# A change to a kernel

A Trainium2 kernel in raw Bass. Each change is traced through the code before it is run; then its result is given, and at the end why.

## The inputs

From the reference program:

~~~python
D_MODEL = 1024
BATCH = 1
SEQ = 512
DEPTH = 2
MLA_HEADS = 8
MLA_Q_LORA = 256
MLA_KV_LORA = 128
MLA_NOPE = 64
MLA_ROPE = 32
MLA_V = 64
SWA_HEADS = 8
SWA_KV_HEADS = 2
SWA_HEAD_DIM = 64
SWA_WINDOW = 128
SB_HEADS = 8
SB_HEAD_DIM = 64
D_FF = 4 * D_MODEL
BLOCK = 128
ROPE_THETA = 10000.0
EPS = 1e-6
N_BRANCHES = 3
MIX_A = MLA_HEADS * MLA_V
MIX_B = SWA_HEADS * SWA_HEAD_DIM
MIX_C = SB_HEADS * SB_HEAD_DIM
SPLIT_SIZES = (
    MLA_Q_LORA, MLA_KV_LORA, MLA_ROPE,
    SWA_HEADS * SWA_HEAD_DIM, SWA_KV_HEADS * SWA_HEAD_DIM, SWA_KV_HEADS * SWA_HEAD_DIM,
    SB_HEADS * SB_HEAD_DIM, SB_HEADS * SB_HEAD_DIM, SB_HEADS * SB_HEAD_DIM,
    N_BRANCHES * D_MODEL,
)
IN_WIDTH = sum(SPLIT_SIZES)
SPLIT_POINTS = [int(v) for v in np.cumsum(SPLIT_SIZES)[:-1]]
kernel_name = "hybrid_mla_swa_sinks_stickbreak_gated"
_drawn_inputs = setup_inputs
def setup_inputs(seed: int = 0) -> dict:
    key = jax.random.key(seed)
    ks = jax.random.split(key, 24)
    f32 = jnp.float32
    def dense(k, fan_in, fan_out):
        return jax.random.normal(k, (DEPTH, fan_in, fan_out), f32) * fan_in ** -0.5
    def gain(k, n):
        return 1.0 + 0.05 * jax.random.normal(k, (DEPTH, n), f32)
    x = jax.random.normal(ks[0], (BATCH, SEQ, D_MODEL), f32)
    start = jax.random.randint(ks[1], (BATCH, 1), 0, 1024, dtype=jnp.int32)
    positions = start + jnp.arange(SEQ, dtype=jnp.int32)[None, :]
    return {
        "x": x,
        "positions": positions,
        "g_mix_pre": gain(ks[2], D_MODEL),
        "w_in": dense(ks[3], D_MODEL, IN_WIDTH),
        "b_gate": 0.02 * jax.random.normal(ks[4], (DEPTH, N_BRANCHES * D_MODEL), f32),
        "g_q_lat": gain(ks[5], MLA_Q_LORA),
        "g_kv_lat": gain(ks[6], MLA_KV_LORA),
        "w_uq": dense(ks[7], MLA_Q_LORA, MLA_HEADS * (MLA_NOPE + MLA_ROPE)),
        "w_ukv": dense(ks[8], MLA_KV_LORA, MLA_HEADS * (MLA_NOPE + MLA_V)),
        "swa_sinks": 0.5 * jax.random.normal(ks[9], (DEPTH, SWA_HEADS), f32),
        "w_o_mla": dense(ks[10], MIX_A, D_MODEL),
        "w_o_swa": dense(ks[11], MIX_B, D_MODEL),
        "w_o_sb": dense(ks[12], MIX_C, D_MODEL),
        "w_out": dense(ks[13], D_MODEL, D_MODEL),
        "g_mix_post": gain(ks[14], D_MODEL),
        "g_mlp_pre": gain(ks[15], D_MODEL),
        "w_up": dense(ks[16], D_MODEL, D_FF),
        "w_down": dense(ks[17], D_FF, D_MODEL),
        "g_mlp_post": gain(ks[18], D_MODEL),
    }
def setup_inputs(seed=0):
    import zlib
    import numpy as np
    out = dict(_drawn_inputs(seed))
    spreads = {}
    factors = {'b_gate': 7.508, 'g_q_lat': 5.988, 'g_kv_lat': 3.084, 'swa_sinks': 7.632}
    for name, (base, spread) in spreads.items():
        noise = np.random.default_rng([zlib.crc32(name.encode()), seed]).standard_normal(out[name].shape)
        drawn = base * np.exp(spread * noise) if base else spread * noise
        out[name] = __import__('jax').numpy.asarray(drawn.astype(out[name].dtype))
    for name, factor in factors.items():
        out[name] = (out[name] * factor).astype(out[name].dtype)
    return out
~~~

## The kernel

This version passes the check below. Parts that the changes do not touch are left out, as marked.

~~~python
from contextlib import ExitStack
import concourse.bass as bass
import numpy as np
from concourse import mybir
ALU = mybir.AluOpType
ACT = mybir.ActivationFunctionType
F32 = mybir.dt.float32
F32R = mybir.dt.float32r
I32 = mybir.dt.int32
P = 128
DEPTH, D, SEQ = 2, 1024, 512
HEADS, HEAD = 8, 64
ROPE_DIM, Q_LORA, KV_LORA = 32, 256, 128
D_FF = 4096
# ... lines 15 to 20 stand in the diff
CH = KT * P
GROUPS = D_FF // D
RING = 4
WARM = 28
def order():
    def mla(h, kinds):
        return [((kind, h), ("mla", h)) for kind in kinds]
    def own(*name):
        return [(name, name)]
    def turned(*name):
        return [(name, None)]
    def o(b, t):
        return [(("o", b, t), ("o", b, t // 2))]
    seq = [e for i in range(4) for e in own("latent", i)]
    seq += own("gate", 0, 0) + own("gate", 0, 1)
    for h in range(HEADS):
        seq += mla(h, ("mla_q", "mla_k") if h % 2 == 0 else ("mla_q",))
        if h == 0:
            seq += [(("mla_v", j), ("mla_v",)) for j in range(NB)]
        elif h + 1 < HEADS:
            seq += own("gate", 0, h + 1)
    seq += own("swa_k") + own("swa_vt") + own("swa_q", 0) + turned("swa_v") + own("swa_q", 1) + own("swa_q", 2)
# ... lines 43 to 70 left out
WIDTH = [4 * P if name == ("mla_v",) else (3 - name[1] % 2) * P if name[0] == "mla" else CH for name in C]
OUT_CHUNKS = [C["out", t] for t in range(KT)]
SIDE = [("latent", 2), ("up", 0, 2)]
APART = [("mla_v", j) for j in range(NB - 1)]
# ... lines 75 to 94 left out
CAUSAL_COLS, BANDED_COLS = 1280, 896
# ... lines 96 to 99 left out
        self.sem, self.per, self.now = sem, per, now
    def __call__(self, n):
        return self.sem, self.per * self.now[0] + n
def trunk(nc, A_x, A_pos, A_w, A_vec, A_const, A_trig, out):
    x_spill = nc.dram_tensor("x_spill", (P, KT, SEQ), F32).ap()
    now = [0]
    with ExitStack() as ctx:
        at = [nc.sbuf_base + (-nc.sbuf_base) % 32]
        def place(name, shape, dt, offset=None):
            size = int(np.prod(shape[1:])) * 4
            if offset is None:
                offset = at[0]
                at[0] += size + (-size) % 32
            return nc.alloc_sbuf_tensor_at(name, shape, dt, offset=offset)
# ... lines 114 to 125 left out
        rstd_x = place("rstd_x", [P, SEQ], F32)
# ... lines 127 to 154 left out
        mv_hi = place("mv_hi", [P, NB, PAIRS, 3, HEAD], F32R, r2 + 28672)
        mv_lo = place("mv_lo", [P, NB, PAIRS, 3, HEAD], F32R, r2 + 28672 + 12288)
# ... lines 157 to 162 left out
        wv_hi = place("wv_hi", [P, NB, 2, P], F32R, r2 + 20480)
        wv_lo = place("wv_lo", [P, NB, 2, P], F32R, r2 + 24576)
# ... lines 165 to 175 left out
        u_lo.append(place("u_lo1", [P, KT, SEQ], F32R, r2 + 16384))
        xsq = place("xsq", [P, KT, SEQ], F32, r2)
        csq = place("csq", [P, 3, SEQ], F32, r2 + 16384)
        ms2, rs02, rst2, rstd2 = (place(n, [P, 2, SEQ], F32, r1 + 4096 * i)
                                  for i, n in enumerate(("ms2", "rs02", "rst2", "rstd2")))
        cst_f = place("cst_f", [P, N_CONST], F32, r1)
        pos_i = place("pos_i", [P, SEQ], I32, r1 + 16384 + 14336)
        r3 = at[0]
        at[0] += 24576
        s_f = place("s_f", [P, CAUSAL_COLS], F32, r3)
        p_hi = place("p_hi", [P, CAUSAL_COLS], F32R, r3 + 5120)
        p_lo = place("p_lo", [P, CAUSAL_COLS], F32R, r3 + 10240)
        fb = [place("fb0", [P, CAUSAL_COLS], F32, r3), place("fb1", [P, CAUSAL_COLS], F32, r3 + 15360)]
        mx = place("mx", [P, SEQ], F32R, r3 + 15360)
        mxr = place("mxr", [P, SEQ], F32R, r3 + 17408)
        bs_f = [place(f"bs_f{s}", [P, BANDED_COLS], F32, r3 + 16896 * s) for s in range(2)]
        bp_hi = place("bp_hi", [P, BANDED_COLS], F32R, r3 + 3584)
        bp_lo = place("bp_lo", [P, BANDED_COLS], F32R, r3 + 7168)
        bmx = [place("bmx0", [P, SEQ], F32R, r1 + 16384 + 14336), place("bmx1", [P, SEQ], F32R, r3 + 10752)]
        bmxr = [place(f"bmxr{s}", [P, SEQ], F32R, r3 + 12800 + 2048 * s) for s in range(2)]
        of = place("of", [P, SEQ], F32, r3 + 20480)
# ... lines 197 to 203 stand in the diff
        rsq = place("rsq", [P, SEQ], F32, r3 + 14336)
        eps_x = place("eps_x", [P, SEQ], F32, r3 + 14336)
        hf = place("hf", [P, 3, SEQ], F32, r3 + 16384)
        gate = place("gate", [P, 2, SEQ], F32, r3 + 20480)
        relu = place("relu", [P, 2, SEQ], F32, r2 + 32768)
        usq = place("usq", [P, 2, SEQ], F32, r3 + 18432)
        cf = place("cf", [P, 3, SEQ], F32, r1 + 16384)
        ra = place("ra", [P, SEQ], F32, r1 + 16384 + 6144)
        rb = place("rb", [P, SEQ], F32, r1 + 16384 + 8192)
        rp_hi = place("rp_hi", [P, SEQ], F32R, r1 + 16384 + 10240)
        rp_lo = place("rp_lo", [P, SEQ], F32R, r1 + 16384 + 12288)
        tables = [place(f"tt{i}", [P, SEQ], F32, r1 + 16384 + (10240, 12288, 2048)[i]) for i in range(3)]
        cos_r, sin_r = cf[:, 1, :], cf[:, 2, :]
        COS, SIN, QPE, KCOS, KSIN = (tab[:, i, :] for i in range(5))
        mqf = place("mqf", [P, SEQ], F32, r1 + 16384 + 14336)
        bank = [ctx.enter_context(nc.psum_tensor(f"bank{i}", [P, SEQ], F32)) for i in range(8)]
        proj, score = bank[0:2], bank[2:5]
        pv_bank, rot_bank, norm_bank = bank[6], bank[7], bank[7]
        side_bank = bank[3]
        band = [[bank[2], bank[3]], [bank[4], bank[5]]]
        stick = [[(bank[2], 0), (bank[3], 0), (bank[4], 0)], [(bank[5], 0), (bank[7], 0), (bank[4], 256)]]
        STICK_COLS = (512, 512, 256)
        vec_loaded, angles_loaded, const_loaded = sem("vec_loaded"), sem("angles_loaded"), sem("const_loaded")
        x_loaded = [sem(f"x_loaded{t}") for t in range(KT)]
        angle_set = sem("angle_set")
        stored = sem("stored")
        spilled = sem("x_spilled")
        setup_act, setup_dve = sem("setup_act"), sem("setup_dve")
        loaded = [sem(f"loaded{s}") for s in range(RING)]
        free = [sem(f"tile_free{b}") for b in range(2)]
        def signal(name, per):
            return Signal(sem(name), per, now)
        whi = signal("w_hi_ready", CHUNKS)
        wlo = signal("w_lo_ready", CHUNKS)
        full = signal("tile_full", TILES)
        side_free = signal("side_free", 2)
        x_sq = signal("x_squared", 8)
        x_sum = signal("x_summed", 3)
        c_sq = signal("latent_squared", 3)
        c_sum = signal("latent_summed", 1)
# ... lines 244 to 250 stand in the diff
        hf_set = signal("latent_scaled", 3)
        lat_h = signal("latent_hi_ready", 3)
        lat_l = signal("latent_lo_ready", 3)
        hhi = signal("h_hi_ready", 16)
        hlo = signal("h_lo_ready", 16)
        scaled_y = signal("scaled_y", 16)
        res = signal("residual", 16)
        rsq_set = signal("rsq_set", 1)
        y_rsq = signal("y_rsq", 8)
        kr_part = signal("kr_part", 2)
        kr_sum = signal("kr_sum", 1)
        kr_hi = signal("kr_hi", 2)
        kr_lo = signal("kr_lo", 2)
        mq_f = signal("mla_q_f", 8)
        mq_h = signal("mla_q_hi", 8)
        mq_l = signal("mla_q_lo", 8)
        mk_h = signal("mla_k_hi", 8)
        mk_l = signal("mla_k_lo", 4)
        mv_h = signal("mla_v_hi", 4)
        mv_l = signal("mla_v_lo", 4)
        mv_ones = signal("mla_v_ones", 2)
# ... lines 272 to 328 left out
        def v_bank(j):
            return (bank[5], bank[7], pv_bank, tile_bank(("mla_v", NB - 1)))[j]
# ... lines 331 to 345 left out
        with nc.Block() as block:
# ... lines 347 to 377 left out
            def _(pe):
# ... lines 379 to 385 left out
                def add(o, stationary, moving):
# ... lines 387 to 391 left out
                def x_square_sum():
                    pe.wait_ge(*x_sum(3))
                    column_sums(norm_bank, [xsq[:, 0, :]]).then_inc(sum_all.sem, 1)
                def norm_sum(j):
                    pe.wait_ge(*summed(7 * j + 7))
                    pe.matmul(norm_bank[:, :], cst[:, ONE, :].bitcast(F32), acc[:, :], start=True, stop=False)
                    pe.wait_ge(*squared(KT * j + KT))
                    pe.matmul(norm_bank[:, :], cst[:, ONE, :].bitcast(F32), sq[:, 1, :], start=False, stop=True)\
# ... lines 400 to 433 left out
                def turn(name, of_name, src):
                    pe.wait_ge(*freed(of_name))
                    take_bank(name)
                    for j in range(NB):
# ... lines 438 to 447 left out
                def scores(pieces, banks, keys, queries, masks):
                    for n, (j, q0, w, b, col) in enumerate(pieces):
# ... lines 450 to 452 left out
                        for i, m in enumerate(masks[:w // P]):
                            mm = add(to[:, off + col + i * P:off + col + (i + 1) * P], cst[:, m, :],
# ... lines 455 to 457 left out
                def less_biggest(n, pieces, banks, biggest_):
                    pe.wait_ge(*mx_all(n + 1))
                    for i, (j, q0, w, b, col) in enumerate(pieces):
                        mm = add(banks[b][:, col:col + w], cst[:, NEG_PART, :], biggest_[:, q0:q0 + w])
# ... lines 462 to 494 left out
                def mla_v(j):
                    c, name = C["mla_v",], ("mla_v", j)
                    s, tok = chunk_at(c), slice(j * P, (j + 1) * P)
                    pe.wait_ge(*wlo(c + 1))
                    if j == NB - 1:
                        take_bank(name)
                    three(v_bank(j)[:, :], [((ckn_hi[:, tok], ckn_lo[:, tok]),
                                             (w_hi[:, s, 0:SEQ], w_lo[:, s, 0:SEQ]))]).then_inc(full.sem, 1)
# ... lines 503 to 513 left out
                def mla_values(h):
                    if h == 0:
                        pe.wait_ge(*mv_l(NB))
# ... lines 517 to 526 left out
                def band_scores(t):
                    pe.wait_ge(*rpo_l(t + 2))
                    pe.wait_ge(*p_exp(banks_of(HEADS + 2 * t)))
                    for n, (j, q0, w, b, col) in enumerate(BANDED):
# ... lines 531 to 536 left out
                        for r in range(2):
                            for i, m in enumerate([MASK_CAUSAL, MASK_PREV][:w // P]):
                                mm = add(band[r][b][:, col + i * P:col + (i + 1) * P], cst[:, m, :], cst[:, IDENT, :])
# ... lines 540 to 565 left out
                def stick_tail(h):
                    pe.wait_ge(*sp_l(h + 1))
                    for n, (j, q0, w, b, col) in enumerate(CAUSAL):
# ... lines 569 to 571 left out
                        for (j2, q2, w2, b2, col2) in CAUSAL:
# ... lines 573 to 577 left out
                            add(o, cst[:, m, :], sp_hi[:, s])
                            add(o, cst[:, m, :], sp_lo[:, s])
                        mm = add(to[:, off + col:off + col + P], cst[:, MASK_STRICT, :], cst[:, IDENT, :])
# ... lines 581 to 597 left out
                for now[0] in range(DEPTH):
# ... lines 599 to 607 left out
                    for j in range(NB):
                        mla_v(j)
# ... lines 610 to 706 left out
            def _(act):
                LN_EXP = "natural_log_exp_and_others"
                def split(c):
# ... lines 710 to 712 left out
                    act.wait_ge(loaded[gc % RING], 16 * (gc // RING + 1))
                    w = WIDTH[c % CHUNKS]
                    act.activation(w_hi[:, gc % RING, 0:w], raw[:, gc % RING, 0:w], ACT.Copy).then_inc(whi.sem, 1)
                def table_sin(n):
                    i = TABLES[n]
                    act.wait_ge(angle_set, n + 1)
                    act.activation(tab[:, i, :], tab[:, i, :], ACT.Sin).then_inc(setup_act, 1)
                def square(j, t, src):
                    if t == 0 and (j or now[0]):
                        act.wait_ge(*summed(7 * j))
                    elif t == 1 and (j or now[0]):
                        act.wait_ge(*sum_all(3 + j if j else 0))
                    elif t > 1:
                        act.wait_ge(*summed(7 * j + max(2, t - 1)))
                    act.activation(sq[:, t % 2, :], src, ACT.Square).then_inc(squared.sem, 1)
                def guess(n, to, src, bias, scale, square=None):
                    act.activation(to, src, ACT.Ln, bias=bias, scale=scale).then_inc(rs_guess.sem, 1)
                    act.wait_ge(*rs_guess(n + 1))
                    act.activation(to, to, ACT.Exp, scale=-0.5).then_inc(rs_guess.sem, 1)
                    if square is not None:
                        act.wait_ge(*rs_guess(n + 2))
# ... lines 734 to 740 stand in the diff
                    act.activation(h_hi[:, t, :], x[:, t, :], ACT.Copy, scale=gain).then_inc(hhi.sem, 1)
                def x_square(t):
                    act.activation(xsq[:, t, :], x[:, t, :], ACT.Square).then_inc(x_sq.sem, 1)
                def soft_out(n):
                    to, rows = dn[0:HEAD, :], slice(HEAD, P)
                    if n < HEADS:
                        if n % 2:
                            to, rows = dn[HEAD:P, :], slice(0, HEAD)
                        act.wait_ge(*pv_full(n + 1))
                        src = pv_bank[rows, :]
                    else:
                        act.wait_ge(*den(n - HEADS + 1))
                        src = dn[rows, :]
                    if n > 0:
                        act.wait_ge(*pv_free(n))
                    act.activation(to, src, ACT.Ln).then_inc(den_inv.sem, 1)
                    act.wait_ge(*den_inv(2 * n + 1))
                    act.activation(to, to, ACT.Exp, scale=-1.0).then_inc(den_inv.sem, 1)
                def band_hi(n):
                    soft_hi(HEADS + n, bs_f[n % 2][:, :], bp_hi[:, :])
                def sink_exp(n):
# ... lines 762 to 764 left out
                    act.activation(dn[HEAD:P, :], bmxr[n % 2][HEAD:P, :].bitcast(F32), ACT.Exp, scale=-1.0,
                                   bias=vec(V_SINK + head, slice(HEAD, P))).then_inc(sink_e.sem, 1)
                def out_hi(n):
                    b, q = n // 2 // PAIRS, n // 2 % PAIRS
                    act.wait_ge(*pv_free(n + 1))
                    act.activation(o_hi[b][:, q, :], of[:, :], ACT.Copy).then_inc(o_h.sem, 1)
                def soft_exp(n):
                    if n < HEADS:
                        to, banks, widths, scale = s_f, score, STICK_COLS, float((HEAD + ROPE_DIM) ** -0.5)
                    else:
                        to, banks, widths, scale = bs_f[n % 2], band[n % 2], (SEQ, BANDED_COLS - SEQ), 1.0
                    if n:
                        act.wait_ge(*p_l(n if n <= HEADS else n - 1))
                    for b, w in enumerate(widths):
                        act.wait_ge(*shift(banks_of(n) + b + 1))
                        act.activation(to[:, b * SEQ:b * SEQ + w], banks[b][:, 0:w], ACT.Exp, scale=scale)\
                           .then_inc(p_exp.sem, 1)
                def soft_hi(n, src, dst):
# ... lines 783 to 785 left out
                    act.activation(dst, src, ACT.Copy).then_inc(p_h.sem, 1)
                def mla_q(h):
                    act.wait_ge(*mq_f(h + 1))
                    act.activation(mq_hi[:, h % 2, :], mqf[:, :], ACT.Copy).then_inc(mq_h.sem, 1)
                    if h % 2 == 0:
                        tile_ready(("mla_k", h))
                        for s in range(2):
                            act.activation(mk_hi[0:HEAD, s, :], tile_bank(("mla_k", h))[HEAD * s:HEAD * (s + 1), :],
                                           ACT.Copy).then_inc(mk_h.sem, 1)
                    split(C["mla", h] + 2)
                def mla_v(j):
                    tile_ready(("mla_v", j))
                    act.activation(mv_hi[:, j, :, 0:3:2, :],
                                   v_bank(j)[:, :].rearrange("p (q r d) -> p q r d", q=PAIRS, r=2), ACT.Copy)\
                       .then_inc(mv_h.sem, 1)
                def rope(n, name, scale):
# ... lines 802 to 804 left out
                    act.activation(rp_hi[:, :], tile_bank(name)[:, :], ACT.Copy, scale=scale).then_inc(rp_h.sem, 1)
                def rope_out(n, dst):
                    act.wait_ge(*rp_sum(n + 1))
                    act.activation(dst, ra[:, :], ACT.Copy).then_inc(rpo_h.sem, 1)
                def stick_in(p, i):
# ... lines 810 to 818 left out
                    act.activation(stick_in_hi(p, i), src, ACT.Copy).then_inc(sbh.sem, 1)
# ... lines 820 to 827 left out
                def stick_hi(h):
# ... lines 829 to 831 left out
                    act.activation(sp_hi[:, :], fb[h % 2][:, :], ACT.Copy).then_inc(sp_h.sem, 1)
# ... lines 833 to 839 left out
                def stick_probs_hi(h):
                    act.wait_ge(*a_exp(3 * h + 3))
                    act.wait_ge(*pv_full(2 * HEADS + h))
                    act.activation(p_hi[:, :], fb[h % 2][:, :], ACT.Copy).then_inc(p_h.sem, 1)
                def stick_out(h):
                    rows = slice(HEAD * (h % 2), HEAD * (h % 2 + 1))
                    act.wait_ge(*pv_full(2 * HEADS + h + 1))
                    act.activation(o_hi[0][rows, h // 2, :], pv_bank[rows, :], ACT.Copy).then_inc(sbo_h.sem, 1)
                def gate_soft(t):
                    to = mix[:, t, :]
                    act.wait_ge(*freed(("gate", 0, t)))
                    act.activation(to, to, ACT.Exp, scale=-1.0, bias=less_b(t)).then_inc(gate_step.sem, 1)
# ... lines 852 to 854 left out
                    act.activation(to, to, ACT.Exp, scale=-1.0).then_inc(mix_gate.sem, 1)
# ... lines 856 to 858 left out
                def mix_high(t):
                    act.wait_ge(*mix_add(KT + t + 1))
                    act.activation(mix_hi[:, t, :], mix[:, t, :], ACT.Copy).then_inc(mix_h.sem, 1)
# ... lines 862 to 886 left out
                act.preload_act_table_set(LN_EXP)
                act.wait_ge(vec_loaded, 16)
                act.wait_ge(x_loaded[0], 16)
                next_in(0, vec(V_PRE, layer=0))
                x_square(0)
                for c in range(3):
                    split(c)
                for t in range(1, KT):
                    act.wait_ge(x_loaded[t], 16)
                    next_in(t, vec(V_PRE + t, layer=0))
                    x_square(t)
                split(3)
                for n in range(3):
                    table_sin(n)
                act.preload_act_table_set(LN_EXP)
                for now[0] in range(DEPTH):
                    tile_ready(("latent", 0))
                    act.activation(cf[:, 0, :], tile_bank(("latent", 0))[:, :], ACT.Copy)\
                       .then_inc(free_of(("latent", 0)), 1)
                    for i in range(3):
                        act.wait_ge(*freed(("latent", i)))
# ... lines 908 to 919 stand in the diff
                        act.wait_ge(*hf_set(i + 1))
                        act.activation(to, hf[:, i, :], ACT.Copy).then_inc(lat_h.sem, 1)
                    act.wait_ge(*kr_sum(1))
                    for s in range(2):
                        act.activation(mk_hi[HEAD:P, s, :], ra[HEAD:P, :], ACT.Copy).then_inc(kr_hi.sem, 1)
                    mla_q(0)
                    act.wait_ge(*kr_lo(1))
# ... lines 927 to 939 stand in the diff
                        if h + 2 < HEADS:
                            mla_q(h + 2)
                        if h == HEADS - 2:
                            rope(0, ("swa_k",), 1.0)
                        if h == HEADS - 1:
                            rope_out(0, wk_hi[:, :])
                            rope(1, ("swa_q", 0), 0.125)
                        soft_out(h)
                        if h + 3 < HEADS:
                            split(C["gate", 0, h + 3] + 2)
                        elif h == HEADS - 3:
                            split(C["swa_k",] + 2)
                        elif h == HEADS - 2:
                            split(C["swa_vt",] + 2)
                        else:
                            split(C["swa_q", 0] + 2)
                        if h + 1 < HEADS:
                            soft_exp(h + 1)
                            soft_hi(h + 1, s_f[:, :], p_hi[:, :])
                        if h % 2:
                            out_hi(h)
# ... lines 961 to 967 left out
                    act.activation(wv_hi[:, :, :, 0:HEAD],
                                   tile_bank(("swa_v",))[:, :].rearrange("p (j v d) -> p j v d", j=NB, v=2),
                                   ACT.Copy).then_inc(wv_h.sem, 1)
# ... lines 971 to 976 left out
                    for t in range(PAIRS):
# ... lines 978 to 982 left out
                        soft_exp(HEADS + n)
# ... lines 984 to 988 left out
                        soft_exp(HEADS + n + 1)
# ... lines 990 to 1057 left out
                    for t in range(KT):
# ... lines 1059 to 1061 left out
                        act.activation(y[:, t, :], tile_bank(name)[:, :], ACT.Copy).then_inc(free_of(name), 1)
# ... lines 1063 to 1088 left out
            def _(dve):
# ... lines 1090 to 1098 left out
                def angle_turns(i):
                    step(dve.tensor_scalar(ang, pos_f, trig_col(i, 0), None, ALU.mult))
                    step(dve.tensor_scalar(turns, ang, 1.0 / TWO_PI, 12582912.0, ALU.mult, ALU.add))
                    step(dve.tensor_scalar(turns, turns, -12582912.0, None, ALU.add))
                def angle_less(i, some):
                    for part in some:
                        step(dve.scalar_tensor_tensor(out=ang, in0=turns, scalar=-part, in1=ang,
                                                      op0=ALU.mult, op1=ALU.add))
# ... lines 1107 to 1109 left out
                def angle_ahead(i):
                    to = tab[:, i, :]
                    step(dve.tensor_scalar(turns, ang, trig_col(i, 1), PI_BELOW, ALU.add, ALU.is_gt))
                    step(dve.scalar_tensor_tensor(out=turns, in0=turns, scalar=-TWO_PI, in1=ang,
                                                  op0=ALU.mult, op1=ALU.add))
                    step(dve.tensor_scalar(turns, turns, trig_col(i, 1), PI_BELOW, ALU.add, ALU.min))
                    step(dve.tensor_scalar(to, turns, -PI_BELOW, None, ALU.max))
                    dve.sem_inc(angle_set, 1)
                def table_sign(i):
                    step(dve.tensor_scalar(tab[:, i, :], tab[:, i, :], trig_col(i, 3), None, ALU.mult))
                def split(c):
                    gc = now[0] * CHUNKS + c
                    if gc >= DEPTH * CHUNKS:
                        return
                    dve.wait_ge(*whi(c + 1))
                    w = WIDTH[c % CHUNKS]
                    dve.tensor_tensor(w_lo[:, gc % RING, 0:w], raw[:, gc % RING, 0:w],
                                      w_hi[:, gc % RING, 0:w].bitcast(F32), ALU.subtract).then_inc(wlo.sem, 1)
                def gather(j, t):
                    if t in (0, KT - 1):
                        return
                    dve.wait_ge(*squared(KT * j + t + 1))
# ... lines 1132 to 1159 stand in the diff
                                             in1=h_hi[:, t, :].bitcast(F32), op0=ALU.mult,
                                             op1=ALU.subtract).then_inc(hlo.sem, 1)
                def residual(n0, gain, then):
                    for t in range(KT + 2):
                        if t < KT:
                            n = n0 + t
                            if t > 2:
                                dve.wait_ge(*res(n - 2))
                            dve.scalar_tensor_tensor(out=hf[:, t % 3, :], in0=y[:, t, :], scalar=vec(gain + t),
                                                     in1=rstd[:, :], op0=ALU.mult, op1=ALU.mult).then_inc(scaled_y.sem, 1)
                        if 1 <= t <= KT:
                            n = n0 + t - 1
                            dve.wait_ge(*scaled_y(n + 1))
                            if n0 == 0:
                                dve.wait_ge(x_loaded[t - 1], 16 * (now[0] + 2))
                            dve.tensor_tensor(x[:, t - 1, :], x[:, t - 1, :], hf[:, (t - 1) % 3, :], ALU.add)\
                               .then_inc(res.sem, 1)
                        if t > 1 and then:
                            then(t - 2)
                def tile_ready(name):
                    dve.wait_ge(*full(T[name] + 1))
                def scaled(name, to, scale=1.0):
                    tile_ready(name)
                    if scale == 1.0:
                        ins = dve.tensor_tensor(to, tile_bank(name)[:, :], rstd_x[:, :], ALU.mult)
                    else:
                        ins = dve.scalar_tensor_tensor(out=to, in0=tile_bank(name)[:, :], scalar=scale, in1=rstd_x[:, :],
                                                       op0=ALU.mult, op1=ALU.mult)
# ... lines 1188 to 1212 left out
                def soft_out(n):
# ... lines 1214 to 1218 left out
                    dve.tensor_tensor(of[rows, :], pv_bank[own, :], dn[own, :], ALU.mult)\
# ... lines 1220 to 1226 left out
                def mla_q(h):
# ... lines 1228 to 1231 left out
                    dve.tensor_tensor(mqf[:, :], tile_bank(name)[:, :], QPE, ALU.mult).then_inc(mq_f.sem, 1)
# ... lines 1233 to 1247 left out
                def mla_v(j):
                    dve.wait_ge(*mv_h((j + 1) % NB + 1))
                    ins = dve.tensor_tensor(mv_lo[:, j, :, 0:3:2, :],
                                            v_bank(j)[:, :].rearrange("p (q r d) -> p q r d", q=PAIRS, r=2),
                                            mv_hi[:, j, :, 0:3:2, :].bitcast(F32), ALU.subtract)
                    ins.then_inc(mv_l.sem, 1)
                    if j == NB - 1:
                        dve.wait_ge(*mv_l(1))
                        dve.sem_inc(free_of(("mla_v", j)), 1)
                def mla_biggest(h):
                    biggest(h, CAUSAL, score, mx)
                def rope_in(n, name, scale):
# ... lines 1260 to 1262 left out
                    if scale == 1.0:
                        dve.tensor_tensor(rp_lo[:, :], tile_bank(name)[:, :], rp_hi[:, :].bitcast(F32), ALU.subtract)\
                           .then_inc(rp_l.sem, 1)
                    else:
                        dve.scalar_tensor_tensor(out=rp_lo[:, :], in0=tile_bank(name)[:, :], scalar=scale,
                                                 in1=rp_hi[:, :].bitcast(F32), op0=ALU.mult, op1=ALU.subtract)\
# ... lines 1269 to 1271 left out
                    dve.scalar_tensor_tensor(out=ra[:, :], in0=tile_bank(name)[:, :], scalar=scale, in1=cos_r,
                                             op0=ALU.mult, op1=ALU.mult).then_inc(free_of(name), 1)
                def rope_turn(n, name, dst, hi):
# ... lines 1275 to 1277 left out
                    dve.tensor_tensor(rb[:, :], rot_bank[:, :], sin_r, ALU.mult).then_inc(rot_used.sem, 1)
                    dve.wait_ge(*rot_used(n + 1))
                    dve.wait_ge(*freed(name))
                    dve.tensor_tensor(ra[:, :], ra[:, :], rb[:, :], ALU.add).then_inc(rp_sum.sem, 1)
# ... lines 1282 to 1286 left out
                def band_den(n):
                    dve.wait_ge(*pv_full(HEADS + n + 1))
                    dve.wait_ge(*sink_e(n + 1))
                    dve.tensor_tensor(dn[HEAD:P, :], pv_bank[HEAD:P, :], dn[HEAD:P, :], ALU.add).then_inc(den.sem, 1)
                def band_lo(n):
                    probs_lo(HEADS + n, bs_f[n % 2][:, :], bp_hi[:, :], bp_lo[:, :])
                def mixed(t):
# ... lines 1294 to 1296 left out
                    dve.tensor_tensor(mix[:, t, :], tile_bank(name)[:, :], mix[:, t, :], ALU.mult)\
# ... lines 1298 to 1340 left out
                def gated(b, t):
# ... lines 1342 to 1348 left out
                    dve.tensor_tensor(g, tile_bank(name)[:, :], g, ALU.mult).then_inc(free_of(name), 1)
# ... lines 1350 to 1353 left out
                def up(g):
                    for t in range(KT):
# ... lines 1356 to 1358 left out
                        if g == 1 and t == 4:
                            norm_refine(MPRE)
                            dve.tensor_tensor(rsq[:, :], rstd[:, :], rstd[:, :], ALU.mult).then_inc(rsq_set.sem, 1)
                        if g == GROUPS - 1:
# ... lines 1363 to 1365 left out
                            dve.scalar_tensor_tensor(out=relu[:, n % 2, :], in0=tile_bank(name)[:, :], scalar=0.0,
                                                     in1=rstd[:, :], op0=ALU.max, op1=ALU.mult).then_inc(free_of(name), 1)
# ... lines 1368 to 1370 left out
                        dve.tensor_tensor(usq[:, n % 2, :], relu[:, n % 2, :], relu[:, n % 2, :], ALU.mult)\
# ... lines 1372 to 1378 left out
                def down(g):
                    for t in range(KT):
# ... lines 1381 to 1385 left out
                        else:
# ... lines 1387 to 1390 left out
                            ins = dve.tensor_tensor(y[:, t, :], tile_bank(name)[:, :], y[:, t, :], ALU.add)
                        ins.then_inc(free_of(name), 1)
                        if g == GROUPS - 2:
                            dve.wait_ge(*freed(name))
                            dve.wait_ge(*rsq_set(1))
                            dve.tensor_tensor(y[:, t, :], y[:, t, :], rsq[:, :], ALU.mult).then_inc(y_rsq.sem, 1)
# ... lines 1397 to 1400 left out
                for l in range(DEPTH):
                    n = KT
                    dve.tensor_scalar(b_less[:, l * n:(l + 1) * n], vec_all[:, l * VECS + V_GATE:l * VECS + V_GATE + n],
                                      -1.0, None, ALU.mult).then_inc(bias_less, 1)
# ... lines 1405 to 1411 left out
                next_lo(0, 0, vec(V_PRE, layer=0))
                next_lo(1, 1, vec(V_PRE + 1, layer=0))
                angle_ahead(3)
                next_lo(2, 2, vec(V_PRE + 2, layer=0))
                next_lo(3, 3, vec(V_PRE + 3, layer=0))
                angle_ahead(2)
                next_lo(4, 4, vec(V_PRE + 4, layer=0))
                next_lo(5, 5, vec(V_PRE + 5, layer=0))
                dve.wait_ge(const_loaded, 16)
                step(dve.tensor_copy(tri01[:, :], cst_f[:, TRI01 * P:(TRI01 + 1) * P]))
                step(dve.tensor_copy(cst[:, :, :], cst_f[:, 0:9 * P].rearrange("p (a c) -> p a c", a=9)))
                next_lo(6, 6, vec(V_PRE + 6, layer=0))
                next_lo(7, 7, vec(V_PRE + 7, layer=0))
                split(3)
                dve.wait_ge(setup_act, 3)
                table_sign(4)
                table_sign(2)
                step(dve.memset(tab[0:HEAD, 2, :], 1.0))
                for now[0] in range(DEPTH):
                    dve.wait_ge(*x_sq(KT))
                    dve.tensor_tensor(xsq[:, 0:4, :], xsq[:, 0:4, :], xsq[:, 4:8, :], ALU.add).then_inc(x_sum.sem, 1)
# ... lines 1433 to 1456 stand in the diff
                    tile_ready(("latent", 3))
                    kr_bank = tile_bank(("latent", 3))
                    dve.tensor_tensor(ra[HEAD:P, :], kr_bank[0:HEAD, :], KCOS[HEAD:P, :], ALU.mult)\
                       .then_inc(kr_part.sem, 1)
                    dve.wait_ge(*sum_all(3))
                    dve.scalar_tensor_tensor(out=ms2[:, 1, :], in0=pv_bank[:, :], scalar=1.0 / KV_LORA, in1=eps_x[:, :],
                                             op0=ALU.mult, op1=ALU.add).then_inc(ms_set.sem, 1)
                    dve.tensor_tensor(rb[HEAD:P, :], kr_bank[HEAD:P, :], KSIN[HEAD:P, :], ALU.mult)\
# ... lines 1465 to 1481 stand in the diff
                    split(7)
                    mla_q(0)
                    dve.wait_ge(*kr_hi(1))
# ... lines 1485 to 1493 stand in the diff
                        mla_v(j)
                    split(C["gate", 0, 2] + 2)
                    probs_lo(0, s_f[:, :], p_hi[:, :], p_lo[:, :])
                    scaled(("gate", 0, 2), mix[:, 2, :])
                    for h in range(HEADS):
                        if h + 1 < HEADS:
                            mla_biggest(h + 1)
                        if h + 2 < HEADS:
                            mla_q(h + 2)
                            mla_qk(h + 2)
                        if h == HEADS - 2:
                            dve.wait_ge(*trig_r(2))
                            rope_in(0, ("swa_k",), 1.0)
                        if h == HEADS - 1:
                            rope_in(1, ("swa_q", 0), 0.125)
                        if h and h % 2 == 0:
                            out_lo(h - 1)
                        soft_out(h)
                        if h + 3 < HEADS:
                            split(C["gate", 0, h + 3] + 2)
                        elif h == HEADS - 3:
# ... lines 1515 to 1533 left out
                        if h == HEADS - 3:
# ... lines 1535 to 1537 left out
                            dve.tensor_tensor(cos_r, COS, rstd_x[:, :], ALU.mult).then_inc(trig_r.sem, 1)
                            dve.tensor_tensor(sin_r, SIN, rstd_x[:, :], ALU.mult).then_inc(trig_r.sem, 1)
# ... lines 1540 to 1543 left out
                    dve.tensor_tensor(wv_lo[:, :, :, 0:HEAD],
                                      tile_bank(("swa_v",))[:, :].rearrange("p (j v d) -> p j v d", j=NB, v=2),
# ... lines 1546 to 1680 left out
            def _(pool):
# ... lines 1682 to 1689 left out
                def mix_in(b, t):
# ... lines 1691 to 1695 left out
                    pool.tensor_tensor(mix[:, t, :], mix[:, t, :], gated_at(b, t), ALU.add).then_inc(mix_add.sem, 1)
                for now[0] in range(DEPTH):
                    pool.wait_ge(*kr_part(1))
                    pool.wait_ge(*freed(("latent", 3)))
                    pool.tensor_tensor(ra[HEAD:P, :], ra[HEAD:P, :], rb[HEAD:P, :], ALU.add).then_inc(kr_part.sem, 1)
                    pool.wait_ge(*kr_part(2))
                    pool.wait_ge(*rs_step(2))
                    pool.tensor_tensor(ra[HEAD:P, :], ra[HEAD:P, :], rstd_x[HEAD:P, :], ALU.mult).then_inc(kr_sum.sem, 1)
# ... lines 1704 to 1721 left out
                    for h in range(HEADS):
# ... lines 1723 to 1726 left out
                        for off in (0, 512, 896, 1024):
                            to = fb[h % 2][:, off:off + P]
                            pool.tensor_tensor(to, to, tri01[:, :], ALU.mult).then_inc(z_mask.sem, 1)
# ... lines 1730 to 1755 left out
def weight_stream(w_in, w_uq, w_ukv, w_o, w_out, w_up, w_down):
# ... lines 1757 to 1759 left out
    both = [np.concatenate([64 * t + r(64), 64 * (t + 4) + r(64)]) for t in range(PAIRS)]
    w_o = [w_o[0], w_o[1][np.concatenate(both)], w_o[2]]
    def make(kind, *a):
# ... lines 1763 to 1770 left out
        if kind == "mla_v":
# ... lines 1772 to 1781 left out
        if kind == "gate":
            return chunk(w_in, 2720 + D * a[0] + P * a[1] + r(P))
# ... lines 1784 to 1787 left out
        if kind == "up":
            return chunk(w_up, D * a[0] + P * a[1] + r(P))
        return chunk(w_down[D * a[0]:D * (a[0] + 1)], P * a[1] + r(P))
    return np.stack([make(*name) for name in C])
def kernel(**inputs):
# ... lines 1793 to 1819 left out
    return got.transpose(1, 0, 2).reshape(D, SEQ).T.reshape(1, SEQ, D)
~~~

## The check

Each version is built for the chip and then run in the instruction-level simulator with its race detector on. The run must end, and the outputs must be finite and agree with the reference within bounds. A version can fail by a data race, a semaphore race, a deadlock, NaN or inf, wrong values, a read of memory that it has not written, or a refusal by the build. The simulator fills memory that was never written with NaN and refuses most reads of bytes that still belong to an earlier tile.

## Change 1, to the kernel above

~~~diff
--- before.py
+++ after.py
@@ -15,6 +15,7 @@
 WINDOW = 128
 EPS = 1e-6
 THETA = 10000.0
+EPS_ROW = EPS * 1024 / 128
 KT = D // P
 NB = SEQ // P
 PAIRS = HEADS // 2
@@ -197,7 +198,6 @@
         dn = place("dn", [P, SEQ], F32, r3 + 22528)
         sq = place("sq", [P, 2, SEQ], F32, r3)
         acc = place("acc", [P, SEQ], F32, r3 + 4096)
-        ms = place("ms", [P, SEQ], F32, r3 + 6144)
         rs0 = place("rs0", [P, SEQ], F32, r3 + 8192)
         rst = place("rst", [P, SEQ], F32, r3 + 10240)
         rstd = place("rstd", [P, SEQ], F32, r3 + 12288)
@@ -244,7 +244,8 @@
         squared = signal("squared", 24)
         summed = signal("summed", 21)
         sum_all = signal("sum_all", 6)
-        ms_set = signal("mean_square_set", 7)
+        ms_set = signal("mean_square_set", 2)
+        eps_set = signal("eps_set", 1)
         rs_guess = signal("rs_guess", 12)
         rs_square = signal("rs_square", 6)
         rs_step = signal("rs_step", 12)
@@ -734,7 +735,7 @@
                         act.activation(square, to, ACT.Square).then_inc(rs_square.sem, 1)
                 def norm_guess(j):
                     act.wait_ge(*sum_all(4 + j))
-                    guess(6 + 2 * j, rs0[:, :], norm_bank[:, :], EPS, 1.0 / D)
+                    guess(6 + 2 * j, rs0[:, :], norm_bank[:, :], 0.0, 1.0 / D)
                 def tile_ready(name):
                     act.wait_ge(*full(T[name] + 1))
                 def next_in(t, gain):
@@ -908,12 +909,13 @@
                         act.activation(csq[:, i, :], cf[:, i, :], ACT.Square).then_inc(c_sq.sem, 1)
                     split(4)
                     act.wait_ge(*sum_all(1))
-                    guess(0, rs0[:, :], norm_bank[:, :], EPS, 1.0 / D, rst[:, :])
+                    act.activation(eps_x[:, :], norm_bank[:, :], ACT.Copy, scale=EPS / D).then_inc(eps_set.sem, 1)
+                    guess(0, rs0[:, :], norm_bank[:, :], 0.0, 1.0 / D, rst[:, :])
                     split(5)
                     split(6)
-                    act.wait_ge(*ms_set(3))
+                    act.wait_ge(*ms_set(1))
                     guess(2, rs02[:, 0, :], ms2[:, 0, :], 0.0, 1.0, rst2[:, 0, :])
-                    act.wait_ge(*ms_set(4))
+                    act.wait_ge(*ms_set(2))
                     guess(4, rs02[:, 1, :], ms2[:, 1, :], 0.0, 1.0, rst2[:, 1, :])
                     split(7)
                     for i, to in enumerate((cqn_hi[:, 0, :], cqn_hi[:, 1, :], ckn_hi[:, :])):
@@ -927,13 +929,13 @@
                     act.activation(mk_lo[HEAD:P, 1, :], mk_lo[HEAD:P, 0, :], ACT.Copy).then_inc(kr_lo.sem, 1)
                     if now[0]:
                         act.wait_ge(spilled, 16 * KT * now[0])
+                    mla_v(NB - 1)
                     split(C["mla_v",] + 2)
-                    mla_v(NB - 1)
                     mla_q(1)
                     for j in range(NB - 1):
                         mla_v(j)
+                    soft_exp(0)
                     split(C["gate", 0, 2] + 2)
-                    soft_exp(0)
                     soft_hi(0, s_f[:, :], p_hi[:, :])
                     act.wait_ge(bias_less, DEPTH)
                     for h in range(HEADS):
@@ -1132,28 +1134,23 @@
                     if t == 1:
                         if j:
                             dve.wait_ge(*sum_all(3 + j))
-                        dve.tensor_tensor(acc[:, :], sq[:, 0, :], sq[:, 1, :], ALU.add).then_inc(summed.sem, 2)
+                        dve.scalar_tensor_tensor(out=acc[:, :], in0=sq[:, 0, :], scalar=EPS_ROW, in1=sq[:, 1, :],
+                                                 op0=ALU.add, op1=ALU.add).then_inc(summed.sem, 2)
                     else:
                         dve.wait_ge(*summed(7 * j + t))
                         dve.tensor_tensor(acc[:, :], acc[:, :], sq[:, t % 2, :], ALU.add).then_inc(summed.sem, 1)
-                def newton(n, mean, start, t, to):
-                    dve.scalar_tensor_tensor(out=t, in0=t, scalar=-0.5, in1=mean,
+                def newton(n, total, count, start, t, to):
+                    dve.scalar_tensor_tensor(out=t, in0=t, scalar=-0.5 / count, in1=total,
                                              op0=ALU.mult, op1=ALU.mult).then_inc(rs_step.sem, 1)
                     dve.wait_ge(*rs_step(2 * n + 1))
                     dve.scalar_tensor_tensor(out=to, in0=t, scalar=1.5, in1=start,
                                              op0=ALU.add, op1=ALU.mult).then_inc(rs_step.sem, 1)
                     dve.wait_ge(*rs_step(2 * n + 2))
-                def mean_square(n, guess):
-                    dve.wait_ge(*rs_guess(guess))
-                    dve.tensor_scalar(ms[:, :], norm_bank[:, :], 1.0 / D, EPS, ALU.mult, ALU.add)\
-                       .then_inc(ms_set.sem, 1)
-                    dve.wait_ge(*ms_set(n))
                 def norm_refine(j):
-                    mean_square(5 + j, 7 + 2 * j)
                     dve.wait_ge(*rs_guess(8 + 2 * j))
                     dve.tensor_tensor(rst[:, :], rs0[:, :], rs0[:, :], ALU.mult).then_inc(rs_square.sem, 1)
                     dve.wait_ge(*rs_square(4 + j))
-                    newton(3 + j, ms[:, :], rs0[:, :], rst[:, :], rstd[:, :])
+                    newton(3 + j, norm_bank[:, :], D, rs0[:, :], rst[:, :], rstd[:, :])
                 def next_lo(t, n, gain):
                     dve.wait_ge(*hhi(n + 1))
                     dve.scalar_tensor_tensor(out=h_lo[:, t, :], in0=x[:, t, :], scalar=gain,
@@ -1433,24 +1430,24 @@
                     dve.wait_ge(*x_sum(1))
                     dve.tensor_tensor(xsq[:, 0:2, :], xsq[:, 0:2, :], xsq[:, 2:4, :], ALU.add).then_inc(x_sum.sem, 1)
                     dve.wait_ge(*x_sum(2))
-                    dve.tensor_tensor(xsq[:, 0, :], xsq[:, 0, :], xsq[:, 1, :], ALU.add).then_inc(x_sum.sem, 1)
+                    dve.scalar_tensor_tensor(out=xsq[:, 0, :], in0=xsq[:, 0, :], scalar=EPS_ROW, in1=xsq[:, 1, :],
+                                             op0=ALU.add, op1=ALU.add).then_inc(x_sum.sem, 1)
                     for i in (1, 2):
                         tile_ready(("latent", i))
                         dve.tensor_copy(cf[:, i, :], tile_bank(("latent", i))[:, :]).then_inc(free_of(("latent", i)), 1)
                     dve.wait_ge(*c_sq(2))
                     dve.tensor_tensor(csq[:, 0, :], csq[:, 0, :], csq[:, 1, :], ALU.add).then_inc(c_sum.sem, 1)
                     split(4)
-                    mean_square(1, 1)
-                    dve.tensor_scalar(eps_x[:, :], ms[:, :], EPS, None, ALU.mult).then_inc(ms_set.sem, 1)
+                    dve.wait_ge(*eps_set(1))
                     dve.wait_ge(*rs_square(1))
-                    newton(0, ms[:, :], rs0[:, :], rst[:, :], rstd_x[:, :])
+                    newton(0, norm_bank[:, :], D, rs0[:, :], rst[:, :], rstd_x[:, :])
                     def latent_scaled(i):
                         dve.scalar_tensor_tensor(out=hf[:, i, :], in0=cf[:, i, :], scalar=vec(V_Q + i),
                                                  in1=rstd2[:, i // 2, :], op0=ALU.mult, op1=ALU.mult).then_inc(hf_set.sem, 1)
                     def latent_lo(i, lo, hi):
                         dve.wait_ge(*lat_h(i + 1))
                         dve.tensor_tensor(lo, hf[:, i, :], hi.bitcast(F32), ALU.subtract).then_inc(lat_l.sem, 1)
-                    dve.wait_ge(*ms_set(2))
+                    dve.wait_ge(*eps_set(1))
                     dve.wait_ge(*sum_all(2))
                     dve.scalar_tensor_tensor(out=ms2[:, 0, :], in0=bank[5][:, :], scalar=1.0 / Q_LORA, in1=eps_x[:, :],
                                              op0=ALU.mult, op1=ALU.add).then_inc(ms_set.sem, 1)
@@ -1465,17 +1462,17 @@
                        .then_inc(free_of(("latent", 3)), 1)
                     split(5)
                     split(6)
-                    dve.wait_ge(*ms_set(3))
+                    dve.wait_ge(*ms_set(1))
                     dve.wait_ge(*rs_square(2))
-                    newton(1, ms2[:, 0, :], rs02[:, 0, :], rst2[:, 0, :], rstd2[:, 0, :])
+                    newton(1, ms2[:, 0, :], 1, rs02[:, 0, :], rst2[:, 0, :], rstd2[:, 0, :])
                     latent_scaled(0)
                     latent_scaled(1)
                     scaled(("gate", 0, 0), mix[:, 0, :])
                     latent_lo(0, cqn_lo[:, 0, :], cqn_hi[:, 0, :])
                     latent_lo(1, cqn_lo[:, 1, :], cqn_hi[:, 1, :])
-                    dve.wait_ge(*ms_set(4))
+                    dve.wait_ge(*ms_set(2))
                     dve.wait_ge(*rs_square(3))
-                    newton(2, ms2[:, 1, :], rs02[:, 1, :], rst2[:, 1, :], rstd2[:, 1, :])
+                    newton(2, ms2[:, 1, :], 1, rs02[:, 1, :], rst2[:, 1, :], rstd2[:, 1, :])
                     latent_scaled(2)
                     scaled(("gate", 0, 1), mix[:, 1, :])
                     latent_lo(2, ckn_lo[:, :], ckn_hi[:, :])
@@ -1485,9 +1482,9 @@
                     dve.tensor_tensor(mk_lo[HEAD:P, 0, :], ra[HEAD:P, :], mk_hi[HEAD:P, 0, :].bitcast(F32),
                                       ALU.subtract).then_inc(kr_lo.sem, 1)
                     mla_qk(0)
+                    mla_v(NB - 1)
                     split(C["mla_v",] + 2)
                     mla_biggest(0)
-                    mla_v(NB - 1)
                     mla_q(1)
                     mla_qk(1)
                     for j in range(NB - 1):
~~~

### Trace

1. Hunks in order.
   - `EPS_ROW = EPS * 1024 / 128` is added.
   - The `ms` buffer (r3+6144) goes.
   - `ms_set` drops from 7 to 2 per layer, and `eps_set` (1 per layer) is new.
   - `norm_guess` loses its EPS bias.
   - ACT writes `eps_x` from `norm_bank` (bank 7), then runs `guess(0)` without bias. Its later waits become `ms_set(1)` and `ms_set(2)`.
   - On ACT, `mla_v(NB - 1)` moves before the split of chunk `C["mla_v",]+2`, and `soft_exp(0)` before the split of `C["gate",0,2]+2`.
   - On DVE, `gather` and the last x-square add take EPS_ROW, `newton` takes total and count, and `mean_square` goes.
   - DVE `mla_v(NB - 1)` moves before a split and `mla_biggest(0)`.

2. Arithmetic of EPS_ROW. 1e-6·8 = 8e-6 is added per partition. The ones product sums 128 rows, giving 1.024e-3 = EPS·D, and dividing by D gives mean + EPS. In `gather` it is added only at t = 1, and t = 2..6 add plain terms. `sq[:, 1, :]` for t = 7 is accumulated by PE without eps, so eps enters once. On the x path only the last of three adds carries it. ONE must be 1.0, since the old code multiplied the same bank by 1/D.

3. `eps_x`. Old value: ms·EPS = (S/D + EPS)·EPS. New value: bank·EPS/D with bank = S + EPS·D, which is identical. ACT Copy with a float scale reads PSUM and writes fp32 SBUF, which is legal for ScalarE.

4. `newton`. t·(-0.5/D)·total equals -0.5·t·mean. For the latent calls count = 1 and `ms2` already holds a mean. Operands are `rst` in SBUF and `norm_bank` in PSUM: one PSUM tensor input, within the limit the Trainium skill's PSUM page sets for VectorE.

5. Bank 7 between ACT and DVE. ACT reads it in the eps Copy and in Ln. Can DVE's `newton(0)` read it at the same time? DVE waits `rs_square(1)`, raised by ACT's Square, which follows Copy, Ln and Exp on a strict FIFO queue and waits for `rs_guess(n + 2)`. Both ACT reads are over. In `norm_refine(j)` the removed wait `rs_guess(7+2j)` is implied by `rs_guess(8+2j)`, because Exp itself waits for Ln's increment.

6. Bank 7 between DVE and PE. The DVE read is now later, after the square. The next printed PE writer after `x_square_sum` is `mla_v(1)`, with `v_bank(1)` = bank[7]. It waits `wlo(c+1)`. With C: latent 0..3, gates 4 and 5, mla 0 at 6, mla_v 7, that is `wlo(8)`, raised by DVE `split(7)`, which stands after `newton(0..2)`. For j = 0, `norm_sum(1)` needs `summed(14)`, which DVE raises after `norm_refine(0)`. For j = 1 the refine at `g == 1 and t == 4` precedes the gathers of j = 2. For j = 2, the next layer's `x_sum(3)` comes from DVE afterwards. Each next printed writer is ordered.

7. `eps_x` changes writer, DVE to ACT, at r3+14336..16384, shared with `rsq`, `p_lo` (to 15360), `mx` and `bmxr`. In layer 1, can ACT overwrite `rsq` still being read by DVE? ACT waits `sum_all(1)`, which follows `pe.wait_ge(*x_sum(3))`, raised by DVE after all its `y_rsq` work. The reads into `ms2` come after `eps_set(1)`. Value 1 in layer 0 and 2 in layer 1 match per = 1. The next printed overwrite nearby, `p_lo` in `probs_lo(0)`, is DVE's own later work, behind its waits for `ms_set(1)` and `ms_set(2)`, which the reads of `eps_x` raise.

8. `ms_set`. Only the two `ms2` writes increment now: `ms2[:,0]` gives 1, `ms2[:,1]` gives 2. ACT waits 1 then 2, and so does DVE. Layer 1: 3 and 4 with per = 2. One engine raises them in its FIFO order. The removed calls with n = 1 and 5..7 have no printed waiter left.

9. Does the early `eps_set(1)` wait on DVE close a cycle? ACT reaches the Copy after `split(4)` and `sum_all(1)`. The latter needs `x_sum(3)`, already issued by DVE. DVE's `split(4)` needs ACT's, also earlier. No cycle.

10. `mla_v(3)` ahead of split 9 on ACT. It waits for the full count of the last V tile. PE needs chunk 7 (`split(7)`, done) and the bank of an earlier tile, `mla_q 0` or `mla_k 0`, freed by DVE `mla_q(0)` or `mla_qk(0)`, both ahead of DVE's `mla_v(3)`. Chunk 9 is gate(0,2), after V in `order()`. `spilled` is still waited before the first `mv_hi` write, and `mv_lo` follows through `mv_h(1)`.

11. DVE `mla_v(3)` now ahead of `mla_biggest(0)`. Would PE's V tiles sit behind `less_biggest(0)`, which waits `mx_all(1)`? Then there is a hang. Lines 599 to 607 of the PE stream are left out. The printed banks point the other way: `v_bank` uses 5, 7, pv and a projection bank, none of `score` 2..4. This remains an open risk with no printed evidence of a cycle.

12. `soft_exp(0)` ahead of split 11. It waits `shift(1..3)` from `less_biggest(0)`. Could PE reach that only after needing chunk 11 or DVE's `scaled(("gate", 0, 2), ...)`? In the earlier code DVE ran `probs_lo(0)` before that `scaled`, and `probs_lo(0)` needs the exponentials. So `less_biggest(0)` had to precede any tile waiting for gate(0,2)'s bank, namely `mla_k 2` with two alternating banks. Chunk 11, gate(0,3), comes after `mla_k 2`. DVE's own `split(11)` waits ACT, which waits PE, which needs from DVE only work issued earlier on DVE, `mla_biggest(0)` among it. No cycle.

13. Order of frees on the `tile_free` semaphores. Neither a split nor `mla_biggest` frees a projection tile, so V3's increment still stands between those of `mla_qk(0)` and `mla_q(1)`. ACT's V order stays 3, 0, 1, 2, matching `mv_h((j + 1) % NB + 1)`.

14. Weighing. The arithmetic is equal, and every new access has an ordering wait. The riskiest new access is DVE's later read of `norm_bank` beside ACT's, closed by `dve.wait_ge(*rs_square(1))` and, toward PE, by `wlo(8)`. The one residue is a hang through the unprinted PE order of step 11, judged unlikely. The forecast is a pass.

Verdict before the run: it passes the check (chance of passing: 86 in 100).

### Result

The version passed the check. It also gave the right result on a Trainium2 chip.

## Why change 1 passed

A near version failed with a data race:

~~~text
PsumBankConflict: PSUM bank conflict (core 0): DVE READ(bank7) and the earlier Activation READ(bank7) both use PSUM bank 7, partitions 0-31, and nothing orders them: the earlier instruction is Activation instruction #32 and engine DVE is only synchronized with Activation instructions through #31.
Prior Instruction I-10273 : ACT Activation out=[dt.float32@eps_x_133_set:[[512, 128], [1, 512]]] in=[dt.float32@bank7_set:[[512, 128], [1, 512]], 0, 0.0000000009765625, 0] func=ActivationFunctionType.Copy  update:S[eps_set]++1
[cut]
~~~

From that version to this one:

~~~diff
--- before.py
+++ after.py
@@ -910,6 +910,6 @@
                     split(4)
                     act.wait_ge(*sum_all(1))
+                    act.activation(eps_x[:, :], norm_bank[:, :], ACT.Copy, scale=EPS / D).then_inc(eps_set.sem, 1)
                     guess(0, rs0[:, :], norm_bank[:, :], 0.0, 1.0 / D, rst[:, :])
-                    act.activation(eps_x[:, :], norm_bank[:, :], ACT.Copy, scale=EPS / D).then_inc(eps_set.sem, 1)
                     split(5)
                     split(6)
@@ -1439,4 +1439,5 @@
                     dve.tensor_tensor(csq[:, 0, :], csq[:, 0, :], csq[:, 1, :], ALU.add).then_inc(c_sum.sem, 1)
                     split(4)
+                    dve.wait_ge(*eps_set(1))
                     dve.wait_ge(*rs_square(1))
                     newton(0, norm_bank[:, :], D, rs0[:, :], rst[:, :], rstd_x[:, :])
~~~

The riskiest spot is PSUM bank 7 (`norm_bank`) early in each layer. Activation reads it twice, in the Copy that fills `eps_x` and in the Ln of `guess(0, ...)`. DVE then reads it in `newton(0, norm_bank[:, :], D, ...)`, where the old code read `ms`.

The rule is in the PSUM page: two engines on one bank and quadrant collide, read against read included. The message applies it too.

Two things keep the reads apart. The Copy now stands before `guess`, and DVE executes `dve.wait_ge(*eps_set(1))`, which the Copy itself raises, before `newton`. The wait `dve.wait_ge(*rs_square(1))` covers the Ln, because Exp waits for Ln and Square waits for Exp.

The near version issued the Copy after `guess` and gave DVE only `rs_square(1)` before `newton`. That is the message's "only synchronized with Activation instructions through #31", the Copy being #32. #31 is likely the Square, and the DVE read is likely `newton`'s first instruction; the message prints neither.

The arithmetic is kept: 128 rows of `EPS_ROW` sum to `EPS * D`. So the bank over D is mean plus EPS, and the Copy scale, 9.765625e-10, is `EPS / D`.

The trace in hindsight. The forecast was right. Step 5 decided it by finding the bank 7 pair and the Copy ahead of the Square. It inferred the Copy's end from the queue alone, and step 14 credits `rs_square(1)`. The direct guard, `eps_set(1)` before `newton`, appears only in step 9 as a possible deadlock.

Step 7 is false in "The next printed overwrite nearby, `p_lo` in `probs_lo(0)`". `mla_biggest(0)` comes earlier and is handed `mx` at r3+15360 to 17408, which overlaps `eps_x` at r3+14336 to 16384. The body of `biggest`, to which it passes `mx`, is left out.

Step 6's placing of `norm_refine(0)` before `summed(14)` rests on left-out lines. Step 11 rested on the unprinted PE order. The pass settles its doubt about a hang, and the chip gave the right result.

To carry over. When a change lets a second engine read a PSUM bank directly instead of an SBUF copy, list every other engine's access to that bank, reads included, and check that the wait before the new read covers the last of them.
